# A change to a kernel

A Trainium2 kernel in raw Bass. Each change is traced through the code before it is run; then its result is given, and at the end why.

## The inputs

From the reference program:

~~~python
D_MODEL = 1024
BATCH = 1
SEQ = 256
DEPTH = 2
N_MIXERS = 2
HEAD_DIM = 128
GDN_HEADS = D_MODEL // HEAD_DIM
GDN_CONV = 4
GDN_CHUNK = 64
NSA_Q_HEADS = D_MODEL // HEAD_DIM
NSA_KV_HEADS = NSA_Q_HEADS // 4
CMP_LEN = 32
CMP_STRIDE = 16
SLC_BLOCK = 64
SLC_TOPK = 16
WINDOW = 512
NSA_Q_BLOCK = 64
MEM_TOKENS = 256
MEM_HEADS = 4
NUM_BUCKETS = 32
MAX_DISTANCE = 128
D_FF = ((8 * D_MODEL // 3 + 255) // 256) * 256
FFN_CONV = 3
MEM_WIDTH = MEM_HEADS * HEAD_DIM
MIX_WIDTH = D_MODEL + MEM_WIDTH
GDN_COLS = 4 * GDN_HEADS * HEAD_DIM + 2 * GDN_HEADS
NSA_KV_WIDTH = NSA_KV_HEADS * HEAD_DIM
NSA_COLS = NSA_Q_HEADS * HEAD_DIM + 6 * NSA_KV_WIDTH + 3 * NSA_Q_HEADS
N_GDN = (DEPTH + 1) // 2
N_NSA = DEPTH // 2
EPS = 1e-6
GRID_W = 64
CTX_LEN = 256
HEAD_DIM_2 = 64
ATTN_WIDTH = D_MODEL // 2
N_Q_HEADS = ATTN_WIDTH // HEAD_DIM_2
N_KV_HEADS = 2
Q_GROUP = N_Q_HEADS // N_KV_HEADS
KV_WIDTH = N_KV_HEADS * HEAD_DIM_2
ATTN_SCALE = HEAD_DIM_2 ** -0.5
Q_BLOCK = 128
N_MOD = 9
def setup_inputs(seed=0):
    out = dict(first_inputs(seed))
    for name, value in second_inputs(seed + 1).items():
        if name != "x":
            out[name + "_2"] = value
    return out
def setup_inputs(seed=0):
    import zlib
    import numpy as np
    out = dict(_drawn_inputs(seed))
    spreads = {}
    factors = {'norm_mix_w': 3.047,
     'norm_ffn_w': 2.767,
     'mem_norm_w': 8.0,
     'gdn_norm_w': 4.857,
     'nsa_cmp_pos_k': 8.0,
     'nsa_cmp_pos_v': 10.825,
     'ffn_conv_b': 4.04,
     'ctx_2': 5.216,
     'b_mod_2': 3.765,
     'qk_norm_g_2': 8.0,
     'pool_scale_2': 5.241,
     'v_norm_g_2': 5.536,
     'b_sp_2': 5.444,
     'rel_bias': 2.908}
    for name, (base, spread) in spreads.items():
        noise = np.random.default_rng([zlib.crc32(name.encode()), seed]).standard_normal(out[name].shape)
        drawn = base * np.exp(spread * noise) if base else spread * noise
        out[name] = __import__('jax').numpy.asarray(drawn.astype(out[name].dtype))
    for name, factor in factors.items():
        out[name] = (out[name] * factor).astype(out[name].dtype)
    return out
~~~

## The kernel

This version passes the check below. Parts that the changes do not touch are left out, as marked.

~~~python
import math
import numpy as np
import concourse.bass as bass
from concourse import mybir
F32 = mybir.dt.float32
F32R = mybir.dt.float32r
BF16 = mybir.dt.bfloat16
ALU = mybir.AluOpType
ACT = mybir.ActivationFunctionType
AX_X = mybir.AxisListType.X
P = 128
S = 256
D = 1024
DK = D // P
TT2 = S // P
NH = 8
C = 64
F = 2816
FB = F // P
MEMH = 4
NCMP = (S - 32) // 16 + 1
NMOD = 9 * DK
# ... lines 23 to 25 left out
RAW = 3
PAIRS = 2
R = 6
MODS = 4
TILES = 16
BUCKETS = 32
def columns(parts):
    at, out = 0, {}
# ... lines 34 to 37 left out
VEC, NVEC = columns([
# ... lines 39 to 48 left out
STREAM = [("mem_kv0", 4), ("gdn_in", 18), ("out0", 6), ("ffn0", 33),
# ... lines 50 to 52 left out
NSLOT = sum(n for _, n in STREAM)
class Queue:
# ... lines 55 to 57 left out
    def wait(self, *ticks):
        for sem, value in ticks:
            if isinstance(value, int):
                if self.seen.get(sem.name, 0) >= value:
                    continue
                self.seen[sem.name] = value
            self.engine.wait_ge(sem, value)
    def done(self, instruction):
        instruction.then_inc(self.sem, 1)
        if self.i is None:
            self.n += 1
            return (self.sem, self.n)
        self.k += 1
        return (self.sem, self.i * self.per + (self.n + self.k))
    def run(self, op, *args, after=(), **kw):
        self.wait(*after)
        if self.apart is not None and self.i is not None:
            self.engine.sem_inc(self.apart, 1)
        return self.done(op(*args, **kw))
    def last(self):
        return (self.sem, self.n)
    def enter(self, i, per):
        self.i, self.per, self.k = i, per, 0
# ... lines 81 to 84 left out
class Ring:
    def __init__(self, raw, high, low, arrived, rounded, split, used):
        self.raw, self.high, self.low = raw, high, low
        self.arrived, self.rounded, self.split_, self.used = arrived, rounded, split, used
        self.g = 0
    def slot(self, i, u):
        at = self.g + u
        high, low = (x[:, at % PAIRS, :].rearrange("p (t c) -> p t c", c=P) for x in (self.high, self.low))
        return (high, low), (self.split_, i * R + (at + 1)), (self.used, i * R + (at + 1))
    def split(self, V, A, i, u, halves=(0, 1)):
        at = self.g + u
        if 0 in halves:
            A.wait((self.arrived[at % RAW], i * (16 * (R // RAW)) + 16 * (at // RAW + 1)))
            if not isinstance(i, int) or at >= PAIRS:
                A.wait((self.used, i * R + (at - PAIRS + 1)))
        n = TILES * P // 2
        for half in halves:
# ... lines 102 to 104 left out
            V.wait((self.rounded, i * (2 * R) + (2 * at + 1 + half)))
# ... lines 106 to 109 left out
def program(nc, src, weights, y_out, scratch):
    def sbuf(name, shape, dt=F32):
        return nc.alloc_sbuf_tensor(name, [P] + shape, dt)
    V = Queue(nc.vector, nc.alloc_semaphore("vector_done"))
    A = Queue(nc.scalar, nc.alloc_semaphore("scalar_done"), apart=nc.alloc_semaphore("apart"))
    T = Queue(nc.tensor, nc.alloc_semaphore("tensor_done"))
    ring = Ring(sbuf("raw", [RAW, TILES * P]), sbuf("high", [PAIRS, TILES * P], F32R),
                sbuf("low", [PAIRS, TILES * P], F32R), [nc.alloc_semaphore(f"arrived{r}") for r in range(RAW)],
                nc.alloc_semaphore("halves_rounded"), nc.alloc_semaphore("slots_split"),
                nc.alloc_semaphore("slots_used"))
    ve, ac, te = nc.vector, nc.scalar, nc.tensor
    X = sbuf("X", [DK, S])
    SIDE = sbuf("SIDE", [DK, S])
    at_proj = nc.sbuf_base
    PROJ = sbuf("PROJ", [36, S])
    MIX = sbuf("MIX", [12, S])
    KV = sbuf("KV", [DK, S])
    at_areas = nc.sbuf_base
    AR = [sbuf(f"AR{n}", [2048]) for n in range(5)]
# ... lines 129 to 134 left out
    tab = sbuf("tab", [NH])
    onehot = sbuf("onehot", [512])
    RINV = sbuf("RINV", [S])
    RINV2 = sbuf("RINV2", [S])
    zeros = sbuf("zeros", [512], BF16)
    epsc = sbuf("epsc", [4])
    mods = sbuf("mods", [2 * NMOD])
    modc = sbuf("modc", [5 * DK])
    gainA = sbuf("gainA", [DK])
    gainB = sbuf("gainB", [DK])
    tiny = sbuf("tiny", [512])
    XH, XL = (nc.alloc_sbuf_tensor_at(name, [P, 12, S], F32R, offset=at_areas + n * 12 * S * 4)
              for n, name in enumerate(("XH", "XL")))
    HIDH, HIDL = (nc.alloc_sbuf_tensor_at(name, [P, 4, S], F32R, offset=at_proj + n * 4 * S * 4)
# ... lines 149 to 152 left out
    ACC = nc.alloc_psum_tensor("ACC", [P, 4, 512], F32)
    WRK = nc.alloc_psum_tensor("WRK", [P, 4, 512], F32)
    def v_(name, k=0, n=None):
        a, b = VEC[name]
        return vec[:, a + k:(a + k + n if n else b)]
# ... lines 158 to 161 left out
    ident, ones = c_("ident"), c_("ones")
# ... lines 163 to 168 left out
    def flat(ps, a, b):
        return ps[:, a:b, :].rearrange("p b c -> p (b c)")
    def everything():
        return [V.last(), A.last(), T.last(), (ring.used, ring.g)]
    loaded = {}
    def load(name, dst, source):
        loaded[name] = (nc.alloc_semaphore("load_" + name), 16)
        nc.sync.dma_start(dst, source).then_inc(loaded[name][0], 16)
# ... lines 177 to 179 left out
    def fill(n):
        nc.sync.dma_start(ring.raw[:, n % RAW, :], weights[n % NSLOT, :, :]).then_inc(ring.arrived[n % RAW], 16)
# ... lines 182 to 189 left out
    def stream_from(n0, n1):
        full = (n1 - n0) // R
        with nc.sync.Fori(0, full) as i:
            for u in range(R):
                nc.sync.wait_ge(ring.split_, i * R + (n0 + u - RAW + 1))
                nc.sync.dma_start(ring.raw[:, (n0 + u) % RAW, :],
                                  weights[bass.ds(i * R + (n0 + u), 1), :, :].rearrange("a p n -> p (a n)")
                                  ).then_inc(ring.arrived[(n0 + u) % RAW], 16)
        for n in range(n0 + full * R, n1):
            nc.sync.wait_ge(ring.split_, n - RAW + 1)
# ... lines 200 to 203 left out
    V.run(ve.memset, STATE[:, :, :], 0.0)
    V.run(ve.memset, tab[BUCKETS:BUCKETS + 1, :], NEG)
    made = V.last()
    for q in (V, A, T):
        q.wait(made, loaded["vec"], loaded["cst"])
    def mm(out, lhsT, rhs, start=True, stop=True, **kw):
        return te.matmul(out, lhsT, rhs, start=start, stop=stop, **kw)
    def mm3(out, parts, tile, xh, xl, start, stop, **kw):
        high, low = parts
        mm(out, high[:, tile, :], xh, start, False, **kw)
        mm(out, high[:, tile, :], xl, False, False, **kw)
# ... lines 215 to 222 stand in the diff
            owed.extend([0, 1])
    def owed_split(n):
        for half in owed[:n]:
            ring.split(V, A, 0, PAIRS - 1, (half,))
# ... lines 227 to 258 stand in the diff
            if not parts:
# ... lines 260 to 272 stand in the diff
        sq = [AR[p // 2][:, (p % 2) * 1024:(p % 2 + 1) * 1024].rearrange("p (k t) -> p k t", t=S) for p in range(4)]
        sel = AR[3][0:16, :].rearrange("p (h c) -> p h c", c=C if half else P)
        made = V.run(ve.tensor_copy, sel[:, 0:16, :], over_cols(ident[0:16, 0:16], C if half else P), after=after)
        sums = WRK[0:16, 3, 0:S]
        T.wait(*after)
        for p, piece in enumerate(blocks):
            t = A.run(ac.activation, sq[p], piece, ACT.Square, after=after)
            T.wait(t)
            for k in range(4):
                b = 4 * p + k
                pick = c_("pick_half")[:, 14 - 2 * b:30 - 2 * b] if half else c_("pick")[:, 15 - b:31 - b]
                last = mm(sums, pick, sq[p][:, k, :], b == 0, b == n - 1)
        r = RINV[0:16, :]
        t = A.run(ac.activation, r, sums, ACT.Sqrt, scale=1.0 / divisor, bias=epsc[0:16, 0:1], after=[T.done(last)])
# ... lines 287 to 289 left out
        for p, piece in enumerate(blocks):
# ... lines 291 to 293 left out
            t = T.done(last)
            V.wait(t)
            factor(p, piece, space.rearrange("p b (k t) -> p (b k) t", t=S))
        return V.last()
    def steps(n, body, per):
        full = n // R if n // R > 1 else 0
        if full:
            with nc.Fori(0, full) as i:
                for q, k in per.items():
                    q.enter(i, k * R)
                for u in range(R):
                    body(i, u)
                for q in per:
                    q.leave(full)
# ... lines 308 to 315 stand in the diff
            if isinstance(i, int) and u < 3:
                T.wait(*banks[u:u + 1])
            else:
                T.wait((reader.sem, i * (R * c) + (base + c * (u - 2))))
            T.wait(made)
            for b in range(2):
                for k in range(DK):
                    if u == 0 and b == 0:
                        T.wait(*ready[k:k + 1])
# ... lines 325 to 330 stand in the diff
    def to_proj(dst, off=0):
        def evacuate(i, u, bank, ready):
            next_split(i, u)
            A.run(ac.activation, dst[:, bass.ds(i * (2 * R) + (2 * u + off), 2), :], bank, ACT.Copy, after=[ready])
        return evacuate
    def open_sums(after):
        T.wait(*after)
        for b in range(4):
            mm(ACC[:, b, :], zeros[:, 0:P], zeros[:, :], skip_group_check=True)
    def add_down(parts, source):
        for kk in range(2):
            for m in range(DK):
                last = mm3(ACC[:, m // 2, (m % 2) * S:(m % 2 + 1) * S], parts, kk * DK + m, *source(kk),
                           False, True, skip_group_check=True)
        return last
    def last_down(parts, source, used):
        ticks = []
# ... lines 348 to 353 left out
        last.then_inc(used[0], 1)
        return ticks + [used]
    def out_projection(n, after):
# ... lines 357 to 365 left out
        for u in range(n):
            parts, made, used = ring.slot(0, u)
            T.wait(made, (V.sem, first + u + 1))
            source = lambda kk: (XH[:, 2 * u + kk, :], XL[:, 2 * u + kk, :])
            if u < n - 1:
                add_down(parts, source).then_inc(used[0], 1)
                next_split(0, u)
        ring.g += n
        ticks = last_down(parts, source, used)
        later_split()
        return ticks
    def add_sums(dst, ready, gate=None):
        for m in range(DK):
            V.wait(ready[m // 2])
            s = ACC[:, m // 2, (m % 2) * S:(m % 2 + 1) * S]
            if gate is None:
                V.run(ve.tensor_tensor, dst[:, m, :], s, dst[:, m, :], ALU.add)
            else:
                V.run(ve.scalar_tensor_tensor, dst[:, m, :], s, gate[:, m:m + 1], dst[:, m, :], ALU.mult, ALU.add)
        return [(V.sem, V.n - DK + 1 + m) for m in range(DK)]
    def feed_forward(conv, after, vectors=(), ready=(), beside=None):
# ... lines 387 to 394 left out
        def up(i, j, u):
            parts, made, used = ring.slot(i, u)
# ... lines 397 to 406 left out
            last.then_inc(used[0], 1)
# ... lines 408 to 412 left out
            else:
# ... lines 414 to 418 left out
                def col(tap):
                    at = VEC["ffn_conv"][0] + (conv * 3 + tap) * FB if tap < 3 else VEC["ffn_bias"][0] + conv * FB
# ... lines 421 to 432 left out
        def parts_of(i, j, t):
            out = hid[:, j % 4, :]
            if not isinstance(i, int) or i or j >= 4:
                A.wait((ring.used, i * R + (base_u + 3 * ((j - 4) // 2) + 5)))
            t = A.run(ac.activation, HIDH[:, j % 4, :], out, ACT.Copy, after=[t])
            V.run(ve.tensor_tensor, HIDL[:, j % 4, :], out, HIDH[:, j % 4, :].bitcast(F32), ALU.subtract, after=[t])
        def down(i, p, u):
            parts, made, used = ring.slot(i, u)
            T.wait(made, (V.sem, i * (4 * cv) + (base_v + cv * (2 * p + 2))))
            add_down(parts, lambda kk: (HIDH[:, (2 * p + kk) % 4, :], HIDL[:, (2 * p + kk) % 4, :])
                     ).then_inc(used[0], 1)
# ... lines 444 to 468 left out
        parts, made, used = ring.slot(0, 0)
        T.wait(made, (V.sem, base_v + cv * FB))
        ticks = last_down(parts, lambda kk: (HIDH[:, (FB - 2 + kk) % 4, :], HIDL[:, (FB - 2 + kk) % 4, :]), used)
# ... lines 472 to 476 left out
    mod_used = nc.alloc_semaphore("mod_blocks_used")
    mod_arrived = [nc.alloc_semaphore(f"mod_arrived{r}") for r in range(MODS)]
# ... lines 479 to 497 left out
    def modulation_block(vectors, i, per_trip, u):
        what, dst = vectors[3:5]
        g = taken[0] + u
        V.wait((mod_arrived[g % MODS], i * (16 * per_trip // MODS) + 16 * (g // MODS + 1)))
        at = vectors[1] + u
        ve.scalar_tensor_tensor(MRING[:, g % MODS, :], MRING[:, g % MODS, :], 1.0, COND[what], ALU.mult, ALU.mult,
                                accum_out=dst[:, bass.ds(i * per_trip + at, 1)]).then_inc(mod_used, 1)
# ... lines 505 to 514 left out
    def attend(units):
        copied, weighted = [], []
        for n in range(len(units) + 2):
# ... lines 518 to 523 left out
            if 1 <= n <= len(units):
# ... lines 525 to 534 left out
                for h in range(count):
                    for kt in range(kts):
                        at = h * kts + kt
# ... lines 538 to 553 left out
    def memory_units(qm):
        vtok = MIX[:, 8:12, :].rearrange("p b t -> p (b t)").rearrange("p (m h d) -> p m h d", m=TT2, h=MEMH)
        PT = AR[1][:, :].rearrange("p (h m q) -> p h m q", h=MEMH, m=TT2)
        def unit(a):
            space = WRK[:, 2 * a:2 * a + 2, :]
            def scores():
                for h in range(MEMH):
                    last = mm(space[:, h // 2, (h % 2) * S:(h % 2 + 1) * S], qm[h][:, a * P:(a + 1) * P], KV[:, h, :])
                return T.done(last)
            def values():
                T.wait(V.last())
                for h in range(MEMH):
                    for m in range(TT2):
                        last = mm(ACC[:, h // 2, (h % 2) * S:(h % 2 + 1) * S], vtok[:, m, h, :], PT[:, h, m, :],
                                  m == 0, m == TT2 - 1)
                A.run(ac.activation, MIX[:, 8:12, :], flat(ACC, 0, 2).rearrange("p (h q) -> p h q", h=MEMH), ACT.Copy,
                      after=[T.done(last)])
            return dict(scores=scores, space=space, view=flat(space, 0, 2).rearrange("p (h k) -> p h k", h=MEMH),
# ... lines 572 to 590 stand in the diff
            A.run(ac.activation, before(block), before(block), ACT.Silu, after=[(V.sem, i * (6 * R) + (base + 6 * u))])
            def tap(b, j):
                return vec[:, bass.ds(block + (b + VEC["gdn_conv"][0] + j * 3 * NH), 1)]
            def out(b, j=3):
                return PROJ[:, bass.ds(block + (b + 2), 1), 3 - j:S].rearrange("p a t -> p (a t)")
            for b in range(2):
                t = A.run(ac.activation, out(b), bank[:, b, :], ACT.Copy, scale=tap(b, 3), after=[ready])
            for b in range(2):
                for j in range(3):
                    t = V.run(ve.scalar_tensor_tensor, out(b, j), bank[:, b, 0:S - 3 + j], tap(b, j), out(b, j),
# ... lines 601 to 607 stand in the diff
        banks = project(12, conv_silu, V, {V: 6, A: 3})
        A.run(ac.activation, PROJ[:, 24:26, :], PROJ[:, 24:26, :], ACT.Silu, after=[V.last()])
        def z_and_queries(i, u, bank, ready):
            next_split(i, u)
# ... lines 612 to 617 stand in the diff
        for a in range(TT2):
            for k in range(DK):
                last = mm(WRK[:, 3, a * 16:(a + 1) * 16], H[:, k, a * P:(a + 1) * P], wba[:, k, :], k == 0, k == DK - 1)
        V.run(ve.tensor_copy, tiny[:, 0:32], WRK[:, 3, 0:32], after=[T.done(last)])
        q, k, v, z = (PROJ[:, 8 * n + 2:8 * n + 10, :] for n in range(4))
        ev = everything()
        qk = [PROJ[:, 4 * n + 2:4 * n + 6, :] for n in range(4)]
        ev = [head_norm(qk, False, 1, lambda n, piece, spread: V.run(
            ve.scalar_tensor_tensor, piece, spread, SCALE if n < 2 else 1.0, piece, ALU.mult, ALU.mult), ev)]
        beta = tiny[:, 32:48].rearrange("p (t h) -> p t h", t=2)
        g = tiny[:, 48:64].rearrange("p (t h) -> p t h", t=2)
        w0 = tiny[:, 64:80].rearrange("p (t h) -> p t h", t=2)
        w1 = tiny[:, 80:96].rearrange("p (t h) -> p t h", t=2)
        V.wait(loaded["rows"])
        A.wait(loaded["rows"])
        t = A.run(ac.activation, beta, ba[:, :, 0:8], ACT.Exp, scale=-1.0, after=ev)
# ... lines 634 to 652 left out
        V.run(ve.tensor_tensor, bg, bg, beta, ALU.mult, after=[ta])
# ... lines 654 to 701 left out
        per = 6
        with nc.Fori(0, 6) as lv:
            V.enter(lv, per)
            mask = cst[:, bass.ds(lv * P + CST["levels"][0], P)]
            for a in range(TT2):
                hs = [slice(a * 1024 + h * P, a * 1024 + (h + 1) * P) for h in range(NH)]
                bank = ACC if a == 0 else WRK
                T.wait((V.sem, lv * per + (base - 1 if a == 0 else base)))
# ... lines 710 to 712 left out
            for a in range(TT2):
                bank = ACC if a == 0 else WRK
                V.run(ve.tensor_tensor, heads(PM[:, a * 1024:(a + 1) * 1024]),
                      flat(bank, 0, 2).rearrange("p (h i) -> p h i", h=NH),
                      mask.unsqueeze(1).broadcast_to([P, NH, P]), ALU.mult, after=[(T.sem, lv * 4 + (T.n + 1 + a))])
            for a in range(TT2):
                hs = [slice(a * 1024 + h * P, a * 1024 + (h + 1) * P) for h in range(NH)]
                bank = ACC if a == 0 else WRK
                T.wait((V.sem, lv * per + (base + 1 + a)))
# ... lines 722 to 737 left out
        done = V.last()
        T.wait(done)
# ... lines 740 to 767 left out
        ready = [V.last(), A.last()]
        T.wait(*ready)
        state = STATE[:, :, :].rearrange("p h d -> p (h d)")
        for n in range(S // C):
# ... lines 772 to 775 left out
            at = [slice(a * 1024 + h * P + r * C, a * 1024 + h * P + (r + 1) * C) for h in range(NH)]
# ... lines 777 to 786 left out
            for h in range(NH):
                last = mm(ACC[:, 2 + n % 2, h * C:(h + 1) * C], VNEW[rows_, h, :], AT[rows_, at[h]],
                          False, True, skip_group_check=True)
            out_t = T.done(last)
            if n < S // C - 1:
                for h in range(NH):
                    last = mm(ACC[:, h // 4, (h % 4) * P:(h % 4 + 1) * P], KD[rows_, hs[h]], VNEW[rows_, h, :])
                t = T.done(last)
                s1 = V.run(ve.tensor_tensor, STATE[:, :, :], STATE[:, :, :], over_cols(gl[:, n, :]), ALU.mult, after=[out_t])
                t = V.run(ve.tensor_tensor, state, flat(ACC, 0, 2), state, ALU.add, after=[t, s1])
            ob = A.run(ac.activation, MIX[:, 0:8, n * C:(n + 1) * C], heads(ACC[:, 2 + n % 2, :]), ACT.Copy, after=[out_t])
            T.wait(t, ob)
        ev = everything()
        o = MIX[:, 0:8, :]
        tz = A.run(ac.activation, z, z, ACT.Silu)
# ... lines 802 to 823 stand in the diff
        gates = tiny[:, 192:240].rearrange("p (t h c) -> p t h c", t=2, c=3)
# ... lines 825 to 831 stand in the diff
        small_ = AR[2][:, 1024:2048]
        hidden = [small_[:, 0:30], small_[:, 32:62]]
        kcT = small_[:, 64:94].rearrange("p (g c) -> p g c", g=2)
        vc = small_[0:NCMP, 128:384].rearrange("p (g d) -> p g d", g=2)
        for n, (part, pos) in enumerate((("k", "pos_k"), ("v", "pos_v"))):
            blk = AR[n + 3][:, 0:960].rearrange("p (l g c) -> p l g c", l=32, g=2)
            for g in range(2):
                for hl in range(2):
                    x = kvp[:, 2 * n + g, hl * 16:hl * 16 + 16 * NCMP].rearrange("p (c l) -> p l c", l=16)
                    V.run(ve.tensor_tensor, blk[:, hl * 16:(hl + 1) * 16, g, :], x,
                          v_(pos, hl * 16, 16).unsqueeze(2).broadcast_to([P, 16, NCMP]), ALU.add, after=ev)
        t = V.last()
        T.wait(t, *ev)
        for n in range(2):
            t = A.run(ac.activation, BH[:, n, :], AR[n + 3][:, 0:960], ACT.Copy, after=[t])
            V.run(ve.tensor_tensor, BL[:, n, :], AR[n + 3][:, 0:960], BH[:, n, :].bitcast(F32), ALU.subtract, after=[t])
        for n in range(2):
            for s in range(2):
                u = 2 * n + s
                parts, made, used = ring.slot(0, u)
                T.wait(made, (V.sem, V.n - 1 + n))
                for l in range(16):
                    at = slice((s * 16 + l) * 30, (s * 16 + l) * 30 + 30)
                    high, low = parts
# ... lines 856 to 858 left out
                last.then_inc(used[0], 1)
                next_split(0, u)
            hid_t = small_[0:30, 384 + n * P:384 + (n + 1) * P]
            T.wait(A.run(ac.activation, hid_t, WRK[0:30, n, 0:P], ACT.Silu, after=[used]))
            t = T.done(te.transpose(WRK[:, 2 + n, 0:30], hid_t, ident[0:30, 0:30]))
            A.run(ac.activation, hidden[n], WRK[:, 2 + n, 0:30], ACT.Copy, after=[t])
        ring.g += 4
        T.wait(A.last())
        mm(WRK[:, 2, 0:30], s_("w2_k"), hidden[0])
        for g in range(2):
            last = mm(WRK[0:NCMP, 3, g * P:(g + 1) * P], hidden[1][:, g * NCMP:(g + 1) * NCMP], s_("w2_v"))
        t = T.done(last)
        A.run(ac.activation, kcT, WRK[:, 2, 0:30].rearrange("p (g c) -> p g c", g=2), ACT.Copy, after=[t])
        cmp_done = A.run(ac.activation, vc, WRK[0:NCMP, 3, 0:S].rearrange("p (g d) -> p g d", g=2), ACT.Copy, after=[t])
        vtok = AR[2][:, 0:1024].rearrange("p (m j d) -> p m j d", m=TT2, j=4)
        T.wait(cmp_done)
        for m in range(TT2):
            for j in range(4):
# ... lines 877 to 883 stand in the diff
        V.wait(vt_done)
        for a in range(TT2):
            pc = AR[3][:, a * 256:a * 256 + 120].rearrange("p (h c) -> p h c", h=NH)
            sc = WRK[:, 2, a * 128:a * 128 + 120].rearrange("p (h c) -> p h c", h=NH)
            y0 = 31 + P * (1 - a)
            mm(sc, flip, table[:, :, y0:y0 + 16 * (NCMP - 1) + 1:16], skip_group_check=True)
            for h in range(NH):
                last = mm(sc[:, h, :], q[:, h, a * P:(a + 1) * P], kcT[:, h // 4, :], False, True, skip_group_check=True)
            t = T.done(last)
            mx, tot = tiny[:, 256 + a * 16:264 + a * 16], tiny[:, 264 + a * 16:272 + a * 16]
            t = V.run(ve.tensor_reduce, mx, sc, AX_X, ALU.max, after=[t])
            t = V.run(ve.tensor_scalar, mx, mx, NEG / 10, None, ALU.max, after=[t])
            t = V.run(ve.tensor_tensor, pc, sc, over_cols(mx, NCMP), ALU.subtract, after=[t])
            t = A.run(ac.activation, pc, pc, ACT.Exp, after=[t])
            t = V.run(ve.tensor_reduce, tot, pc, AX_X, ALU.add, after=[t])
# ... lines 899 to 918 left out
        def unit(j, a):
# ... lines 920 to 924 left out
            def scores():
# ... lines 926 to 932 left out
                return T.done(last)
            def values():
                for h in range(4):
                    mm(out[:, g * 4 + h, :], vtok[:, 0, j, :], PTs[:, h, 0, :], False, True, skip_group_check=True)
                    last = mm(out[:, g * 4 + h, P:S], vtok[:, 1, j, :], PTs[:, h, 1, P:S], False, True,
                              skip_group_check=True)
                if j >= 2:
                    V.run(ve.tensor_copy, MIX[:, 4 * g:4 * g + 4, :], out[:, 4 * g:4 * g + 4, :], after=[T.done(last)])
            return dict(scores=scores, space=space, view=sc, stats=tiny[:, 288 + 16 * a:304 + 16 * a], scale=1.0,
                        prob=heads(AR[0][:, a * 1024:(a + 1) * 1024], 4)[:, :, 0:nk], gate=gates[:, a, g * 4:g * 4 + 4, 1 + br],
                        turned=PTs[:, :, 0:a + 1, a * P:(a + 1) * P], values=values if a else None)
        attend([unit(j, a) for j in range(4) for a in range(TT2)] + memory_units(qm))
    def modulation_of(layer, part, which):
        if which == "c_ctx":
            return modc[:, part * DK:(part + 1) * DK]
# ... lines 948 to 958 stand in the diff
        gate = tiny[:, 320:328]
        V.run(ve.tensor_scalar, gate, modulation_of(layer, 3 * n + 2, which), 0.5, None, ALU.mult, after=[V.last()])
# ... lines 961 to 971 stand in the diff
                block = 2 * u
                if block == 0:
                    A.run(ac.activation, KK[:, :, w * S:(w + 1) * S], bank, ACT.Copy, after=[ready])
                elif block == 2:
                    A.run(ac.activation, VT[:, w * S:(w + 1) * S], bank[:, 0, :], ACT.Copy, after=[ready])
                    if w == 1:
                        A.run(ac.activation, pool[:, 0, :], bank[:, 1, :], ACT.Copy, after=[ready])
                elif block in (4, 6):
                    A.run(ac.activation, PROJ[:, block - 4:block - 2, :], bank, ACT.Copy, after=[ready])
                elif block == 8:
                    A.run(ac.activation, pool[:, 1:3, :], bank, ACT.Copy, after=[ready])
# ... lines 983 to 990 stand in the diff
            if u >= 3:
                T.wait((A.sem, base + (1, 3, 4)[u - 3]))
            T.wait(made)
            for b in range(2):
# ... lines 995 to 1000 stand in the diff
            keys_values(1)(0, u, WRK[:, u % 3, :].rearrange("p (b t) -> p b t", b=2), used)
        ring.g += 6
        ev = everything()
        sq = AR[0]
        ev = [head_norm([PROJ[:, 0:4, :], PROJ[:, 4:8, :]], True, C, lambda n, piece, spread: V.run(
            ve.scalar_tensor_tensor, piece, spread, v_("qk_norm", n, 1), piece, ALU.mult, ALU.mult), ev)]
        T.wait(*ev)
        for b in range(4):
            mm(WRK[:, b // 2, (b % 2) * S:(b % 2 + 1) * S], c_("rope"), PROJ[:, b, :])
        for g in range(2):
            last = mm(WRK[:, 2, g * S:(g + 1) * S], c_("rope"), KK[:, g, S:2 * S])
        t = T.done(last)
        swapped = flat(WRK, 0, 3).rearrange("p (b t) -> p b t", t=S)
        turn = sq[:, 0:1536].rearrange("p (b t) -> p b t", t=S)
        V.run(ve.tensor_tensor, turn, swapped, over_rows(c_("sin"), 6), ALU.mult, after=[t])
        for dst, part in ((PROJ[:, 0:4, :], turn[:, 0:4, :]), (KK[:, :, S:2 * S], turn[:, 4:6, :])):
# ... lines 1017 to 1019 left out
        ev = everything()
        T.wait(*ev)
# ... lines 1022 to 1027 left out
        def unit(g, a):
# ... lines 1029 to 1034 left out
            def values():
# ... lines 1036 to 1040 left out
                T.wait(A.run(ac.activation, MIX[:, 2 * g:2 * g + 2, :], WRK[:, 0:2, 0:S], ACT.Copy, after=[T.done(last)]))
# ... lines 1042 to 1045 left out
        ev = everything()
# ... lines 1047 to 1049 left out
        V.run(ve.memset, pa, 0.0, after=ev)
# ... lines 1051 to 1069 left out
    def gmlp(blocks):
        T.wait(*modulated(X, 1, 1, "c", blocks))
# ... lines 1072 to 1080 left out
        for a in range(TT2):
            for g in range(NH):
                last = te.transpose(ACC[:, 2 * a + g // 4, (g % 4) * P:(g % 4 + 1) * P], VN[:, g, a * P:(a + 1) * P], ident)
        t = A.run(ac.activation, AR[1][:, :], flat(ACC, 0, 4), ACT.Copy, after=[T.done(last), V.last()])
        T.wait(t, loaded["bsp"], loaded["w_sp"])
        wsp = KV[:, 0:4, :].rearrange("p b t -> p (b t)").rearrange("p (g q) -> p g q", g=NH)
        for a in range(TT2):
            for g in range(NH):
                o = WRK[:, 2 * a + g // 4, (g % 4) * P:(g % 4 + 1) * P]
                mm(o, vtok[:, a, g, :], wsp[:, g, :], True, False)
                last = mm(o, ones[0:1, :], VNEW[0:1, g, :], False, True)
            t = T.done(last)
            V.run(ve.tensor_tensor, MIX[:, 0:8, a * P:(a + 1) * P],
                  flat(WRK, 2 * a, 2 * a + 2).rearrange("p (g t) -> p g t", g=NH), u[:, :, a * P:(a + 1) * P],
                  ALU.mult, after=[t])
        return add_sums(X, out_projection(4, everything()), modulation_of(1, 5, "c"))
    stream_from(RAW, NSLOT + 1)
    for n in range(PAIRS):
# ... lines 1099 to 1106 stand in the diff
        loaded[name] = (nc.alloc_semaphore("load_" + name), 16)
        G.dma_start(COND[name], src[name].partition_broadcast(P)).then_inc(loaded[name][0], 16)
    T.wait(*everything())
    A.wait(*everything())
    attend(memory_units([PROJ[:, b, :] for b in (34, 35, 0, 1)]))
    blocks = add_sums(X, out_projection(6, everything()))
    free = everything()
    ready = rms_norm(H, X, v_("norm_ffn", 0, DK), [], blocks=blocks)
# ... lines 1115 to 1123 stand in the diff
    nc.scalar.dma_start(SIDE[:, :, :], src["ctx"]).then_inc(load_side, 16)
    loaded["w_sp"] = (nc.alloc_semaphore("load_w_sp"), 16)
    nc.scalar.wait_ge(A.sem, A.n)
    nc.scalar.dma_start(KV[:, 0:4, :], src["w_sp"].rearrange("p (k t) -> p k t", t=S)).then_inc(loaded["w_sp"][0], 16)
# ... lines 1128 to 1151 stand in the diff
    loaded["bsp"] = (nc.alloc_semaphore("load_bsp"), 16)
    G.dma_start(VNEW[0:1, :, :].rearrange("p h d -> p (h d)"), src["bsp"].unsqueeze(0)).then_inc(loaded["bsp"][0], 16)
    V.wait(V.last())
    blocks = half_ffn(X, 1, 0, "c", blocks)
    blocks = gmlp(blocks)
    half_ffn(X, 1, 2, "c", blocks)
    assert ring.g == NSLOT
    stored = nc.alloc_semaphore("out_stored")
    nc.sync.wait_ge(V.sem, V.n)
    nc.sync.dma_start(y_out, X[:, :, :]).then_inc(stored, 16)
    nc.sync.wait_ge(stored, 16)
def shape_constants():
# ... lines 1164 to 1205 left out
    onehot = np.zeros((BUCKETS + 1, 512), np.float32)
# ... lines 1207 to 1225 left out
def kernel(**inputs):
# ... lines 1227 to 1236 left out
    parts = {
# ... lines 1238 to 1250 left out
    parts.update(ffn2c=ff[0, 0], ffn2=ff[0, 0], ffn3=ff[0, 1], ffn4=ff[1, 0], ffn5=ff[1, 1])
# ... lines 1252 to 1267 left out
    cst, onehot = shape_constants()
# ... lines 1269 to 1280 left out
    scratch = nc.dram_tensor("bias_line", (NH, 512), F32, kind="Internal").ap()
# ... lines 1282 to 1284 left out
~~~

## The check

Each version is built for the chip and then run in the instruction-level simulator with its race detector on. The run must end, and the outputs must be finite and agree with the reference within bounds. A version can fail by a data race, a semaphore race, a deadlock, NaN or inf, wrong values, a read of memory that it has not written, or a refusal by the build. The simulator fills memory that was never written with NaN and refuses most reads of bytes that still belong to an earlier tile.

## Change 1, to the kernel above

~~~diff
--- before.py
+++ after.py
@@ -215,8 +215,11 @@
         return mm(out, low[:, tile, :], xh, False, stop, **kw)
     def next_split(i, u):
         at = ring.g + u + PAIRS
-        if not isinstance(i, int) or at <= NSLOT:
+        if (i, u) == (0, held[0]):
+            owed.extend([0, 1])
+        elif not isinstance(i, int) or at <= NSLOT:
             ring.split(V, A, i, u + PAIRS)
+    held = [None]
     owed = []
     def later_split():
         if ring.g + PAIRS - 1 <= NSLOT:
@@ -227,32 +230,41 @@
         del owed[:n]
     def root_table():
         A.run(ac.activation, epsc[:, 2:3], epsc[:, 3:4], ACT.Sqrt)
-    def root_mean_square(dst, source, after, blocks=None):
+    def squares(source, after, blocks=None):
         sq = AR[4][:, :].rearrange("p (k t) -> p k t", t=S)
-        sums = WRK[:, 3, 0:S]
         A.wait(*after)
         V.wait(*after)
-        T.wait(*after)
+        ticks = []
         for k in range(DK):
             t = A.run(ac.activation, sq[:, k, :], source[:, k, :], ACT.Square, after=[blocks[k]] if blocks else ())
             if k % 2:
-                T.wait(V.run(ve.tensor_tensor, sq[:, k, :], sq[:, k - 1, :], sq[:, k, :], ALU.add, after=[t]))
-                last = mm(sums, ones, sq[:, k, :], k == 1, k == DK - 1)
+                ticks.append(V.run(ve.tensor_tensor, sq[:, k, :], sq[:, k - 1, :], sq[:, k, :], ALU.add, after=[t]))
+        return ticks
+    def root_mean_square(dst, pairs):
+        sums = WRK[:, 3, 0:S]
+        for n, t in enumerate(pairs):
+            T.wait(t)
+            last = mm(sums, ones, AR[4][:, (2 * n + 1) * S:(2 * n + 2) * S], n == 0, n == len(pairs) - 1)
         t = T.done(last)
         owed_split(1)
         t = A.run(ac.activation, dst, sums, ACT.Sqrt, scale=1.0 / D, bias=epsc[:, 0:1], after=[t])
         return V.run(ve.reciprocal, dst, dst, after=[t])
     def rms_norm(dst, source, gain, after, shift=None, parts=True, blocks=None):
-        t = root_mean_square(RINV[:, :], source, after, blocks)
+        T.wait(*after)
+        t = root_mean_square(RINV[:, :], squares(source, after, blocks))
         ready = normed(dst, source, gain, RINV, t, shift, parts)
         owed_split(1)
         return ready
+    def low_part(k, dst, shift, t):
+        return V.run(ve.scalar_tensor_tensor, XL[:, k, :], dst[:, k, :],
+                     0.0 if shift is None else shift[:, k:k + 1], XH[:, k, :].bitcast(F32),
+                     ALU.add, ALU.subtract, after=[t])
+    def high_part(k, dst, shift, t):
+        if shift is None:
+            return A.run(ac.activation, XH[:, k, :], dst[:, k, :], ACT.Copy, after=[t])
+        return A.run(ac.activation, XH[:, k, :], dst[:, k, :], ACT.Identity, bias=shift[:, k:k + 1], after=[t])
     def normed(dst, source, gain, rinv, t, shift=None, parts=True):
         ready = []
-        def low_part(k, t):
-            ready.append(V.run(ve.scalar_tensor_tensor, XL[:, k, :], dst[:, k, :],
-                               0.0 if shift is None else shift[:, k:k + 1], XH[:, k, :].bitcast(F32),
-                               ALU.add, ALU.subtract, after=[t]))
         for k in range(DK):
             t = V.run(ve.scalar_tensor_tensor, dst[:, k, :], source[:, k, :], gain[:, k:k + 1], rinv[:, :],
                       ALU.mult, ALU.mult, after=[t] if k == 0 else ())
@@ -260,13 +272,26 @@
                 ready.append(t)
                 continue
             if k:
-                low_part(k - 1, high)
-            if shift is None:
-                high = A.run(ac.activation, XH[:, k, :], dst[:, k, :], ACT.Copy, after=[t])
-            else:
-                high = A.run(ac.activation, XH[:, k, :], dst[:, k, :], ACT.Identity, bias=shift[:, k:k + 1], after=[t])
+                ready.append(low_part(k - 1, dst, shift, high))
+            high = high_part(k, dst, shift, t)
         if parts:
-            low_part(DK - 1, high)
+            ready.append(low_part(DK - 1, dst, shift, high))
+        return ready
+    def project_two(n, evacuate, ready, source, gain, blocks, shift=None):
+        dst = AR[3][:, :].rearrange("p (k t) -> p k t", t=S)
+        pairs = squares(source, [], blocks)
+        ticks = []
+        def norm():
+            t = root_mean_square(RINV2[:, :], pairs)
+            ticks.extend(normed(dst, source, gain, RINV2, t, parts=False))
+        held[0] = n - 1
+        project(n, evacuate, A, {A: 1}, ready=ready, beside={n // 2 - 1: norm})
+        held[0] = None
+        for q in (V, A):
+            q.wait((ring.used, ring.g))
+        highs = [high_part(k, dst, shift, ticks[k]) for k in range(DK)]
+        ready = [low_part(k, dst, shift, highs[k]) for k in range(DK)]
+        owed_split(2)
         return ready
     def head_norm(blocks, half, divisor, factor, after):
         n = 4 * len(blocks)
@@ -308,8 +333,11 @@
         for u in range(full * R, n):
             body(0, u)
         ring.g += n
-    def project(n, evacuate, reader, per, ready=(), banks=()):
+    def project(n, evacuate, reader, per, ready=(), banks=(), beside={}):
         base, c = reader.n, per[reader]
+        if n // R > 1:
+            T.wait(*ready)
+            ready = ()
         def body(i, u):
             parts, made, used = ring.slot(i, u)
             bank = u % 3
@@ -325,6 +353,8 @@
                     last = mm3(WRK[:, bank, b * S:(b + 1) * S], parts, b * DK + k, XH[:, k, :], XL[:, k, :],
                                k == 0, k == DK - 1)
             last.then_inc(used[0], 1)
+            if isinstance(i, int) and u in beside:
+                beside[u]()
             evacuate(i, u, WRK[:, bank, :].rearrange("p (b t) -> p b t", b=2), used)
         steps(n, body, per)
         return [(reader.sem, max(base + c * max(m + 1, 0), 0)) for m in range(n - 3, n)] if n % 3 == 0 else None
@@ -572,19 +602,22 @@
                         prob=heads(AR[0][:, a * 1024:(a + 1) * 1024], MEMH), stats=tiny[:, 288 + 16 * a:304 + 16 * a],
                         scale=SCALE, gate=None, turned=PT[:, :, :, a * P:(a + 1) * P], values=values if a else None)
         return [unit(a) for a in range(TT2)]
-    def memory_keys(layer):
+    def memory_input(layer, after):
         mem_n = AR[3][:, :].rearrange("p (k t) -> p k t", t=S)
-        t = rms_norm(mem_n, SIDE, v_("mem_norm", layer * DK, DK), [loaded["side"]] + everything())
-        project(4, to_proj(KV), A, {A: 1}, ready=t)
-        T.wait(A.last())
+        return rms_norm(mem_n, SIDE, v_("mem_norm", layer * DK, DK), after)
+    def memory_keys(layer, ready, blocks):
+        return project_two(4, to_proj(KV), ready, X, v_("norm_mix", layer * DK, DK), blocks)
+    def memory_values():
+        T.wait(A.last(), V.last())
         for m in range(TT2):
             for h in range(MEMH):
                 last = te.transpose(ACC[:, m, h * P:(h + 1) * P], KV[:, MEMH + h, m * P:(m + 1) * P], ident)
-        A.run(ac.activation, MIX[:, 8:12, :].rearrange("p b t -> p (b t)"), flat(ACC, 0, 2), ACT.Copy, after=[T.done(last)])
-    def gated_delta_mixer():
+        t = A.run(ac.activation, MIX[:, 8:12, :].rearrange("p b t -> p (b t)"), flat(ACC, 0, 2), ACT.Copy,
+                  after=[T.done(last)])
+        V.wait(t)
+        T.wait(t)
+    def gated_delta_mixer(ready):
         H = AR[3][:, :].rearrange("p (k t) -> p k t", t=S)
-        t = rms_norm(H, X, v_("norm_mix", 0, DK), [loaded["x"]] + everything())
-        T.wait(t[0])
         def conv_silu(i, u, bank, ready):
             next_split(i, u)
             block = i * (2 * R) + 2 * u
@@ -601,7 +634,7 @@
                               ALU.mult, ALU.add, after=[t])
         def before(block):
             return PROJ[:, bass.ds(block, 2), :]
-        T.wait(*t)
+        T.wait(A.last(), *ready)
         V.run(ve.memset, PROJ[:, 0:2, :], 0.0, after=[A.last()])
         base = V.n
         A.wait(V.last())
@@ -612,6 +645,7 @@
             at = (26 + 2 * u) % 36
             A.run(ac.activation, PROJ[:, at:at + 2, :], bank, ACT.Copy, after=[ready])
         project(6, z_and_queries, A, {A: 1}, banks=banks)
+        memory_values()
         T.wait(loaded["small"])
         ba = tiny[:, 0:32].rearrange("p (t c) -> p t c", t=2)
         wba = s_("w_ba").rearrange("p (k c) -> p k c", c=16)
@@ -802,22 +836,26 @@
         t = head_norm([o[:, 0:4, :], o[:, 4:8, :]], False, P, lambda n, piece, spread: V.run(
             ve.scalar_tensor_tensor, piece, spread, v_("gdn_norm"), piece, ALU.mult, ALU.mult), ev)
         V.run(ve.tensor_tensor, o, o, z, ALU.mult, after=[t, tz])
-    def sparse_mixer():
+    def bias_table():
+        T.wait(loaded["tab"], loaded["onehot"])
+        last = mm(WRK[0:NH, 3, :], tab[0:BUCKETS + 1, :], onehot[0:BUCKETS + 1, :])
+        t = A.run(ac.activation, tiny[0:NH, :], WRK[0:NH, 3, :], ACT.Copy, after=[T.done(last), V.last()])
+        T.wait(t)
+        put = nc.alloc_semaphore("bias_line_stored")
+        loaded["table"] = (nc.alloc_semaphore("bias_table_loaded"), 16)
+        nc.gpsimd.wait_ge(*t)
+        nc.gpsimd.dma_start(scratch, tiny[0:NH, :]).then_inc(put, 16)
+        nc.gpsimd.wait_ge(put, 16)
+        over = bass.AP(tensor=scratch.tensor, offset=0, ap=[[1, P], [512, NH], [1, 384]])
+        nc.gpsimd.dma_start(PROJ[:, 24:36, :].rearrange("p b t -> p (b t)").rearrange("p (h y) -> p h y", h=NH), over
+                            ).then_inc(loaded["table"][0], 16)
+    def sparse_mixer(ready):
         H = AR[3][:, :].rearrange("p (k t) -> p k t", t=S)
-        t = rms_norm(H, X, v_("norm_mix", DK, DK), everything())
-        T.wait(*t, loaded["tab"], loaded["onehot"])
-        last = mm(WRK[0:NH, 3, :], tab[0:BUCKETS + 1, :], onehot[0:BUCKETS + 1, :])
-        line = AR[4][0:NH, 0:512]
-        t = A.run(ac.activation, line, WRK[0:NH, 3, :], ACT.Copy, after=[T.done(last)])
-        put, got = nc.alloc_semaphore("bias_line_stored"), nc.alloc_semaphore("bias_table_loaded")
-        A.wait(t)
-        nc.scalar.dma_start(scratch, line).then_inc(put, 16)
-        nc.scalar.wait_ge(put, 16)
         table = PROJ[:, 24:36, :].rearrange("p b t -> p (b t)").rearrange("p (h y) -> p h y", h=NH)
-        over = bass.AP(tensor=scratch.tensor, offset=0, ap=[[1, P], [512, NH], [1, 384]])
-        nc.scalar.dma_start(table, over).then_inc(got, 16)
+        project(12, to_proj(PROJ), A, {A: 1}, ready=ready)
+        memory_values()
+        A.wait(loaded["table"])
         wg = s_("w_gate").rearrange("p (k c) -> p k c", c=24)
-        T.wait(t)
         for a in range(TT2):
             for k in range(DK):
                 last = mm(WRK[:, 3, a * 24:(a + 1) * 24], H[:, k, a * P:(a + 1) * P], wg[:, k, :], k == 0, k == DK - 1)
@@ -825,7 +863,6 @@
         t = A.run(ac.activation, tiny[:, 192:240], WRK[:, 3, 0:48], ACT.Exp, scale=-1.0, after=[T.done(last)])
         t = V.run(ve.tensor_scalar, tiny[:, 192:240], tiny[:, 192:240], 1.0, None, ALU.add, after=[t])
         V.run(ve.reciprocal, tiny[:, 192:240], tiny[:, 192:240], after=[t])
-        project(12, to_proj(PROJ), A, {A: 1})
         q, kvp, qm = PROJ[:, 0:8, :], PROJ[:, 8:20, :], [PROJ[:, 20 + h, :] for h in range(MEMH)]
         ev = everything()
         qs = V.run(ve.tensor_scalar, q, q, SCALE, None, ALU.mult, after=ev)
@@ -877,7 +914,7 @@
                 block = (6 if j < 2 else 10) + j % 2
                 last = te.transpose(WRK[:, m, j * P:(j + 1) * P], kvp[:, block, m * P:(m + 1) * P], ident)
         vt_done = A.run(ac.activation, AR[2][:, 0:1024], flat(WRK, 0, 2), ACT.Copy, after=[T.done(last)])
-        T.wait((got, 16), qs)
+        T.wait(loaded["table"], qs)
         flip = c_("flip")
         PCT = MIX[:, 0:8, :]
         pcT = AR[4][0:NCMP, :].rearrange("p (h q) -> p h q", h=NH)
@@ -948,11 +985,14 @@
         return mods[:, layer * NMOD + part * DK:layer * NMOD + (part + 1) * DK]
     def add_bias(dst, first, n):
         V.run(ve.tensor_tensor, dst, dst, v_("b_mod", first, n), ALU.add, after=[(mod_used, taken[0])])
+    def input_gain(layer, n, which, after=()):
+        V.run(ve.scalar_tensor_tensor, gainA[:, :], modulation_of(layer, 3 * n + 1, which), 1.0,
+              v_("norm_g", (layer * 3 + n) * DK, DK), ALU.add, ALU.mult, after=[V.last()] + list(after))
+        return gainA
     def modulated(source, layer, n, which, blocks):
         dst = AR[3][:, :].rearrange("p (k t) -> p k t", t=S)
         ev = everything() if blocks is None else []
-        V.run(ve.scalar_tensor_tensor, gainA[:, :], modulation_of(layer, 3 * n + 1, which), 1.0,
-              v_("norm_g", (layer * 3 + n) * DK, DK), ALU.add, ALU.mult, after=ev)
+        input_gain(layer, n, which, ev)
         return rms_norm(dst, source, gainA, ev, modulation_of(layer, 3 * n, which), blocks=blocks)
     def half_ffn(stream, layer, n, which, blocks=None, vectors=(), ready=None, beside=None):
         free = everything()
@@ -961,11 +1001,10 @@
         if ready is None:
             ready = modulated(stream, layer, n, which, blocks)
         return add_sums(stream, feed_forward(None, free, vectors, ready, beside), gate)
-    def attention_and_pool(blocks):
+    def attention_and_pool(ready, blocks):
         KK = PROJ[:, 4:8, :].rearrange("p b t -> p (b t)").rearrange("p (g t) -> p g t", g=2)
         VT = PROJ[:, 8:10, :].rearrange("p b t -> p (b t)")
         pool = PROJ[:, 10:14, :]
-        T.wait(*modulated(SIDE, 0, 1, "c_ctx", None))
         def keys_values(w):
             def evacuate(i, u, bank, ready):
                 next_split(i, u)
@@ -983,8 +1022,9 @@
                 else:
                     A.run(ac.activation, pool[:, 3, :], bank[:, 0, :], ACT.Copy, after=[ready])
             return evacuate
-        project(2, keys_values(0), A, {A: 1})
-        T.wait(*modulated(X, 0, 1, "c", None), A.last())
+        gain = input_gain(0, 1, "c")
+        ready = project_two(2, keys_values(0), ready, X, gain, blocks, modulation_of(0, 3, "c"))
+        T.wait(A.last())
         base = A.n
         for u in range(6):
             parts, made, used = ring.slot(0, u)
@@ -995,6 +1035,8 @@
                 if u == 5 and b == 1:
                     continue
                 for k in range(DK):
+                    if u == 0 and b == 0:
+                        T.wait(ready[k])
                     last = mm3(WRK[:, u % 3, b * S:(b + 1) * S], parts, b * DK + k, XH[:, k, :], XL[:, k, :],
                                k == 0, k == DK - 1)
             last.then_inc(used[0], 1)
@@ -1099,8 +1141,10 @@
         ring.split(V, A, 0, n)
     H = AR[3][:, :].rearrange("p (k t) -> p k t", t=S)
     G = nc.gpsimd
-    memory_keys(0)
-    gated_delta_mixer()
+    ready = memory_input(0, [loaded["side"]])
+    for q_ in (A, V):
+        q_.wait(loaded["x"])
+    gated_delta_mixer(memory_keys(0, ready, None))
     G.wait_ge(V.sem, V.n)
     G.wait_ge(T.sem, T.n)
     for name in ("c", "c_ctx"):
@@ -1115,9 +1159,12 @@
     for name in ("c", "c_ctx"):
         t = A.run(ac.activation, COND[name], COND[name], ACT.Silu, after=[loaded[name]])
     V.wait(t)
-    blocks = add_sums(X, feed_forward(0, free, (8, 0, 0, "c_ctx", modc), ready))
-    memory_keys(1)
-    sparse_mixer()
+    inputs = []
+    def memory_norm():
+        bias_table()
+        inputs.append(memory_input(1, [(ring.used, ring.g)]))
+    blocks = add_sums(X, feed_forward(0, free, (8, 0, 0, "c_ctx", modc), ready, memory_norm))
+    sparse_mixer(memory_keys(1, inputs[-1], blocks))
     load_side = nc.alloc_semaphore("in_context")
     nc.scalar.wait_ge(V.sem, V.n)
     nc.scalar.wait_ge(T.sem, T.n)
@@ -1128,24 +1175,28 @@
     blocks = add_sums(X, out_projection(6, everything()))
     free = everything()
     ready = rms_norm(H, X, v_("norm_ffn", DK, DK), [], blocks=blocks)
-    blocks = add_sums(X, feed_forward(1, free, (8, 0, 0, "c", mods), ready))
-    rms_norm(H, X, v_("final_norm"), [], parts=False, blocks=blocks)
-    V.run(ve.tensor_copy, X[:, :, :], H, after=[V.last()])
-    add_bias(modc[:, :], 0, 5 * DK)
-    add_bias(mods[:, 0:5 * DK], 0, 5 * DK)
+    def context_norm():
+        add_bias(modc[:, :], 0, 5 * DK)
+        add_bias(mods[:, 0:5 * DK], 0, 5 * DK)
+        V.wait(V.last(), (ring.used, ring.g))
+        A.wait(V.last(), (ring.used, ring.g), (load_side, 16))
+        inputs.append(modulated(SIDE, 0, 0, "c_ctx", [V.last()] * DK))
+    blocks = add_sums(X, feed_forward(1, free, (8, 0, 0, "c", mods), ready, context_norm))
+    rms_norm(X, X, v_("final_norm"), [], parts=False, blocks=blocks)
     V.wait(V.last())
-    for q_ in (V, A):
-        q_.wait((load_side, 16))
     ready = []
     def tokens_norm():
         for q_ in (V, A):
             q_.wait((ring.used, ring.g))
         ready.extend(modulated(X, 0, 0, "c", [V.last()] * DK))
-    half_ffn(SIDE, 0, 0, "c_ctx", vectors=(8, 40, 0, "c", mods), beside=tokens_norm)
-    half_ffn(X, 0, 0, "c", vectors=(8, 80, 0, "c", mods), ready=ready)
-    add_bias(mods[:, 5 * DK:15 * DK], 5 * DK, 10 * DK)
-    V.wait(V.last())
-    blocks = attention_and_pool(None)
+    half_ffn(SIDE, 0, 0, "c_ctx", vectors=(8, 40, 0, "c", mods), ready=inputs[-1], beside=tokens_norm)
+    def context_input():
+        add_bias(mods[:, 5 * DK:15 * DK], 5 * DK, 10 * DK)
+        for q_ in (V, A):
+            q_.wait((ring.used, ring.g), V.last())
+        inputs.append(modulated(SIDE, 0, 1, "c_ctx", [V.last()] * DK))
+    blocks = half_ffn(X, 0, 0, "c", vectors=(8, 80, 0, "c", mods), ready=ready, beside=context_input)
+    blocks = attention_and_pool(inputs[-1], blocks)
     blocks = half_ffn(X, 0, 2, "c", blocks, vectors=(4, 120, 4, "c", mods))
     add_bias(mods[:, 15 * DK:18 * DK], 15 * DK, 3 * DK)
     G.wait_ge(mod_used, taken[0])
~~~

### Trace

1. Hunks in order.
- `next_split` gains `held`: slot `(0, held[0])` goes to `owed`.
- `root_mean_square` splits into `squares` (AR[4]) and the sums (WRK bank 3). `low_part` and `high_part` move out.
- `project_two` is new: AR[3], AR[4], RINV2, XH/XL, ring slots.
- `project` gains `beside` and an early `T.wait(*ready)` for n = 12.
- `memory_keys` splits in three. `memory_values` (ACC 0:2, MIX 8:12) moves behind the projections.
- `bias_table` is new: WRK bank 3, `tiny[0:8]`, DRAM `scratch`, PROJ 24:36, gpsimd DMAs.
- `input_gain` writes gainA. `attention_and_pool` uses `project_two(2, ...)`.
- The main line moves norms into `beside` callbacks, and `final_norm` works in place on X.

2. Does `held` lose or misnumber a slot? For n = 4 with start g, the bodies split g+2, g+3 and g+4 at u = 0, 1, 2. At u = 3 the pair [0,1] is owed. After `ring.g += n`, `owed_split(2)` calls `ring.split(V, A, 0, 1, ...)`, which is slot g+4+1 = g+5. The dropped call was g+3+2 = g+5. For n = 2, the deferred slot is g+3 both ways. The four matmul bodies need only slots up to g+3, already split.

3. Could `owed` already hold [0,1] when `project_two` begins? `squares` drains nothing, and `project` emits g+2 at u = 0. An owed g+1 would then come late: V would need `rounded` increments for g+1, T would wait on `split_ >= g+2`, and the Sqrt would wait on T. Only the first owed half precedes that Sqrt, so this would hang. Is the state reached? At layer 0 the initial splits leave `owed` empty. At the other two calls it depends on the tail of `feed_forward`, which is left out. The original sequence `half_ffn(SIDE, ..., beside=tokens_norm)` then `half_ffn(X, ..., ready=ready)` also has no norm between, so some drain must exist around a feed-forward with `beside`. Both new `project_two` calls follow a feed-forward with `beside`. Whether the drain sits at its tail or at the next one's head is not printed, so no finding rests on it, but it stays a risk.

4. WRK reuse in `project_two(4)`: u = 3 returns to bank 0 and waits for `A.sem >= base + 1`. Evacuation u = 0 is `base+1`, because `norm` is called at u = 1, after evacuation 0. The added Sqrt takes base+2 and disturbs nothing. n = 2 never reuses a bank. The bank 3 sums wait for V ticks emitted after the previous reciprocal, which waited for the previous Sqrt read.

5. AR[4]: `squares` on X follows the sums of the memory norm. A's earlier Sqrt had `after=[t]` with T's last sum, and A stands behind it in FIFO order with its completion carried through V. The new Square writes are ordered after T's reads. For layer 1, `after=[blocks[k]]` gates each X block.

6. AR[3]: `normed(..., parts=False)` overwrites the memory norm. A's high-part reads of it were each awaited by `low_part` on V, and V waits for the new Sqrt. XH/XL are rewritten only after `q.wait((ring.used, ring.g))`, with `ring.g` already advanced, so the T reads of all n slots are complete. Each low part waits for its own high part.

7. `project(12, ..., ready=ready)` in the sparse mixer: on trip 0, u = 0 it waits for A.sem at base-2. The 8 high parts were the last A ticks, so the earlier evacuations lie at or below base-8. On trip 1, u = 0 the value is base+4, the evacuation of block u = 3 on bank 0. Trip 1, u = 5 waits for base+9, evacuation 8, also bank 2. The ready ticks are awaited once before the loop.

8. `memory_values` waits for A.last and V.last, so KV, ACC and the conv bank readers are finished. V and T then wait for the MIX copy. KV is not written by the intervening PROJ projections. H in AR[3] survives for the `wba` and `wg` matmuls.

9. `bias_table`: T waits for tab and onehot. The bank output is 8 x 512 fp32, one bank. A copies it to tiny after T and V.last; gpsimd waits for that A tick, stores, waits `put >= 16`, then loads the table. That satisfies the Trainium skill's DMA page, which says a dependent DMA needs the first one's full completion count. PROJ 24:36 had readers in the memory attention, complete through T before this A tick. HIDH/HIDL take PROJ blocks 0 to 7, and the 12-slot projection writes 0:24, so neither meets the table. A waits for `loaded["table"]` before rewriting tiny 192:240, and T waits before reading the table. The omitted MRING placement cannot be compared.

10. `context_norm`: A waits for `load_side`, and V reads SIDE in `normed` only after A's Sqrt, so the load reaches V. The bias adds wait for `(mod_used, taken[0])`. Forty vectors fit five trips of eight; whether `taken[0]` is current at the callback is in omitted code. `modulated` supplies eight ticks, and XH then survives `rms_norm(X, X, parts=False)`, which touches X, AR[4], RINV and WRK bank 3, not XH. In place is safe: V starts after the Sqrt, hence after every Square read X.

11. `context_input` adds bias to 5*DK..15*DK, filled by the vectors at 40 and 80, and normalises SIDE with modc parts 3 and 4 after its own feed-forward. In attention, `input_gain(0, 1, "c")` waits for V.last. Evacuations into PROJ 4:8 follow A's waits on `blocks`, which come after the last down matmul. The six-slot loop then has `T.wait(A.last())` and per-k `T.wait(ready[k])`.

12. Tuple test `(i, u) == (0, held[0])` inside a Fori: with `held[0]` None no branch is taken for integer i. For a loop register the builder's comparison is not visible, so this remains unknown behaviour.

13. The riskiest new access is the XH/XL rewrite under ring reuse, closed by `q.wait((ring.used, ring.g))`. The remaining doubts are the hidden owed-split drain, which would give a hang, and the hidden `taken[0]` timing. The printed lines establish no fault, so the forecast is a pass with moderate confidence.

Verdict before the run: it passes the check (chance of passing: 71 in 100).

### Result

The version was refused by the build.

~~~text
ValueError: Cannot take boolean of RuntimeValue at compile time! Try & or | instead
  line 330, in steps: body(i, u)
  line 358, in body: evacuate(i, u, WRK[:, bank, :].rearrange("p (b t) -> p b t", b=2), used)
  line 622, in conv_silu: next_split(i, u)
  line 218, in next_split: if (i, u) == (0, held[0]):
~~~

## Trying a fix

Step 12 of the trace located it as unknown behaviour. `conv_silu` (line 622) passes a Fori register to `next_split`; tuple equality at line 218 tests `i == 0` before `u`, asking a RuntimeValue for a boolean even while `held[0]` is None. The `isinstance(i, int)` test must come first.

~~~diff
--- before.py
+++ after.py
@@ -216,5 +216,5 @@
     def next_split(i, u):
         at = ring.g + u + PAIRS
-        if (i, u) == (0, held[0]):
+        if isinstance(i, int) and (i, u) == (0, held[0]):
             owed.extend([0, 1])
         elif not isinstance(i, int) or at <= NSLOT:
~~~

With the type test first, a loop register goes straight to `ring.split`, and integer calls keep their deferral: u = 3 of four slots, u = 1 of two. No count or space changes. The other new branch, `u in beside`, already has its type test. The refusal may still hide a later fault, mainly an owed split not yet drained when `project_two` begins, or a bias addition ahead of its blocks. These rest on left-out lines, so some doubt remains. Chance of passing: 80 in 100.

The patched version passed the check.

The run confirms that the type test in front of the tuple removes the refusal. It also shows that neither the undrained owed split nor the early bias addition that the forecast feared stops this check; the left-out lines behind both stay unread, and the patched version was not run on a chip. The patch cures the fault for the check, adds no order and gives up no part of the change.

## Why change 1 failed

The rule comes from the message: a value known only when the kernel runs has no truth at build time. Python decides a tuple comparison from the left and needs the truth of its first pair before it looks at the second. Before the change, `if not isinstance(i, int) or at <= NSLOT:` settled the loop case by type alone, so the value of `i` was never asked for.

On a chip. The build refuses this version, so no program exists and nothing reaches a chip.

The trace in hindsight. Step 12 reached the exact line and failed to close it. It wrote that with `held[0]` None "no branch is taken for integer i" and called the loop case "unknown behaviour". Step 13 then omitted it from the doubts and forecast a pass.

It never asked what Python must do with a loop value inside the comparison. Step 7 had already followed `project(12, ...)` over two trips, so a loop value in `next_split` was established. `if isinstance(i, int) and u < 3:` in `project` and the test in `parts_of` both put the type test first; the new test in `next_split` compares `i` without it.

The possible hang of step 3 is not borne out: the patched version keeps the same `owed` handling in `project_two` and ran to its end.

To carry over. When a change adds a Python `if` to a helper called both from unrolled bodies and from a `Fori`, check that a type test such as `isinstance(i, int)` screens out the loop value before Python needs the truth of that value or of a comparison that includes it, tuple equality included.
